# Attention tail rework: later query and output-reload schedule, PE warm-up matmuls, a third weight-staging slot and re-budgeted scratch memory

A Trainium2 kernel in Tile, reviewed for correctness before it was run.

## The reference

~~~python
import math, functools
import jax, jax.numpy as jnp
from jax import lax
import numpy as np
D_MODEL = 1024
BATCH = 1
SEQ = 1024
DEPTH = 2
DEC_BATCH = 8
DEC_SEQ = 16
PAST_LEN = 256
CHUNK = 64
HEAD_DIM = 64
N_A_LAYERS = DEPTH // 2
N_B_LAYERS = DEPTH - N_A_LAYERS
N_HEADS_A = 16
N_KV_A = 4
WINDOW = 128
A_BACK = WINDOW // CHUNK
N_HEADS_B = 16
B_BACK = 8
B_REACH = B_BACK * CHUNK
REL_CLIP = 128
N_BUCKETS = 32
T5_MAX_DIST = 128
D_FF = 2816
CONV_W = 3
LN_EPS = 1e-5
DEEPNORM_ALPHA = (2.0 * DEPTH) ** 0.25
DEEPNORM_BETA = (8.0 * DEPTH) ** -0.25
ATTN_SCALE = HEAD_DIM ** -0.5
NEG_INF = -1e30
kernel_name = 'yoco_streaming_swa_chunkband_encoder'
def layer_norm(x, g, b):
    xf = x.astype(jnp.float32)
    mu = xf.mean(-1, keepdims=True)
    var = jnp.square(xf - mu).mean(-1, keepdims=True)
    y = (xf - mu) * lax.rsqrt(var + LN_EPS)
    return (y * g.astype(jnp.float32) + b.astype(jnp.float32)).astype(x.dtype)
def t5_bias(table, qpos, kpos):
    rel = kpos[None, :] - qpos[:, None]
    nb = N_BUCKETS // 2
    max_exact = nb // 2
    n = jnp.abs(rel)
    large = max_exact + (jnp.log(jnp.maximum(n, 1).astype(jnp.float32) / max_exact)
                         / math.log(T5_MAX_DIST / max_exact) * (nb - max_exact)).astype(jnp.int32)
    large = jnp.minimum(large, nb - 1)
    bucket = jnp.where(rel > 0, nb, 0) + jnp.where(n < max_exact, n, large)
    return jnp.transpose(table[bucket], (2, 0, 1))
def relclip_bias(table, qpos, kpos):
    d = jnp.clip(qpos[:, None] - kpos[None, :], -REL_CLIP, REL_CLIP) + REL_CLIP
    return table[:, d]
def band_attend(q, k, v, qpos, kpos, bias, sinks, n_back):
    B, Lq, H, hd = q.shape
    Lk, KV = k.shape[1], k.shape[2]
    G = H // KV
    qg = q.reshape(B, Lq, KV, G, hd)
    s = jnp.einsum('bqkgd,bskd->bkgqs', qg, k).astype(jnp.float32) * ATTN_SCALE
    s = s + bias.reshape(KV, G, Lq, Lk).astype(jnp.float32)
    qc = qpos // CHUNK
    kc = kpos // CHUNK
    valid = (kpos[None, :] >= 0) & (kc[None, :] <= qc[:, None]) & (kc[None, :] >= qc[:, None] - n_back)
    s = jnp.where(valid, s, NEG_INF)
    if sinks is None:
        p = jax.nn.softmax(s, axis=-1)
    else:
        sink = sinks.astype(jnp.float32).reshape(KV, G, 1, 1)
        m = jnp.maximum(s.max(-1, keepdims=True), sink)
        e = jnp.exp(s - m)
        p = e / (e.sum(-1, keepdims=True) + jnp.exp(sink - m))
    o = jnp.einsum('bkgqs,bskd->bqkgd', p.astype(v.dtype), v)
    return o.reshape(B, Lq, H * hd)
def attn_prompt(q, k, v, n_back, bias_fn, sinks):
    B, S, H, hd = q.shape
    n_chunks = S // CHUNK
    band = (n_back + 1) * CHUNK
    pad = n_back * CHUNK
    kp = jnp.pad(k, ((0, 0), (pad, 0), (0, 0), (0, 0)))
    vp = jnp.pad(v, ((0, 0), (pad, 0), (0, 0), (0, 0)))
    def one_chunk(ci):
        start = ci * CHUNK
        qc = lax.dynamic_slice_in_dim(q, start, CHUNK, axis=1)
        kc = lax.dynamic_slice_in_dim(kp, start, band, axis=1)
        vc = lax.dynamic_slice_in_dim(vp, start, band, axis=1)
        qpos = start + jnp.arange(CHUNK, dtype=jnp.int32)
        kpos = start - pad + jnp.arange(band, dtype=jnp.int32)
        return band_attend(qc, kc, vc, qpos, kpos, bias_fn(qpos, kpos), sinks, n_back)
    o = lax.map(one_chunk, jnp.arange(n_chunks, dtype=jnp.int32))
    return jnp.swapaxes(o, 0, 1).reshape(B, S, H * hd)
def attn_sample(q, k_new, v_new, k_cache, v_cache, n_back, bias_fn, sinks):
    B, T, H, hd = q.shape
    P = k_cache.shape[1]
    k = jnp.concatenate([k_cache.astype(k_new.dtype), k_new], axis=1)
    v = jnp.concatenate([v_cache.astype(v_new.dtype), v_new], axis=1)
    qpos = PAST_LEN + jnp.arange(T, dtype=jnp.int32)
    kpos = PAST_LEN - P + jnp.arange(P + T, dtype=jnp.int32)
    return band_attend(q, k, v, qpos, kpos, bias_fn(qpos, kpos), sinks, n_back)
def conv_ffn(h, prev, w_up, conv_w, conv_b, w_down):
    u = h @ w_up
    B, T, C = u.shape
    if prev is None:
        prev = jnp.zeros((B, CONV_W - 1, C), u.dtype)
    ue = jnp.concatenate([prev.astype(u.dtype), u], axis=1)
    y = conv_b
    for tap in range(CONV_W):
        y = y + conv_w[tap] * ue[:, tap:tap + T]
    a, g = jnp.split(y, 2, axis=-1)
    out = (jax.nn.gelu(g) * a) @ w_down
    return out, ue[:, T:]
def run_group(x, c, cache_a_k, cache_a_v, cache_b_k, cache_b_v, state_conv,
              w_ada, b_ada, ln_g, ln_b, w_qkv_a, w_o_a, sinks_a, t5_table,
              w_ada_kv, b_ada_kv, w_kv_b, w_q_b, w_o_b, relpos_b,
              w_up, conv_w, conv_b, w_down):
    prompt = cache_a_k is None
    B, T, _ = x.shape
    sc = jax.nn.silu(c)
    new_ak, new_av, new_conv = [], [], []
    k_b = v_b = None
    qa = N_HEADS_A * HEAD_DIM
    ka = N_KV_A * HEAD_DIM
    for l in range(DEPTH):
        ada = (sc @ w_ada[l] + b_ada[l])[:, None, :]
        sh_m, sc_m, g_m, sh_f, sc_f, g_f = jnp.split(ada, 6, axis=-1)
        h = x * (1 + sc_m) + sh_m
        if l < N_A_LAYERS:
            qkv = h @ w_qkv_a[l]
            q = qkv[..., :qa].reshape(B, T, N_HEADS_A, HEAD_DIM)
            k = qkv[..., qa:qa + ka].reshape(B, T, N_KV_A, HEAD_DIM)
            v = qkv[..., qa + ka:].reshape(B, T, N_KV_A, HEAD_DIM)
            bias_fn = functools.partial(t5_bias, t5_table)
            if prompt:
                o = attn_prompt(q, k, v, A_BACK, bias_fn, sinks_a[l])
                rows = min(WINDOW, T)
                new_ak.append(k[:, T - rows:])
                new_av.append(v[:, T - rows:])
            else:
                o = attn_sample(q, k, v, cache_a_k[l], cache_a_v[l], A_BACK, bias_fn, sinks_a[l])
                new_ak.append(k)
                new_av.append(v)
            mix = o @ w_o_a[l]
        else:
            j = l - N_A_LAYERS
            q = (h @ w_q_b[j]).reshape(B, T, N_HEADS_B, HEAD_DIM)
            bias_fn = functools.partial(relclip_bias, relpos_b[j])
            if prompt:
                o = attn_prompt(q, k_b, v_b, B_BACK, bias_fn, None)
            else:
                o = attn_sample(q, k_b, v_b, cache_b_k, cache_b_v, B_BACK, bias_fn, None)
            mix = o @ w_o_b[j]
        x = layer_norm(DEEPNORM_ALPHA * x + (1 + g_m) * mix, ln_g[l, 0], ln_b[l, 0])
        h = x * (1 + sc_f) + sh_f
        f, conv_rows = conv_ffn(h, None if prompt else state_conv[l], w_up[l], conv_w[l], conv_b[l], w_down[l])
        new_conv.append(conv_rows)
        x = layer_norm(DEEPNORM_ALPHA * x + (1 + g_f) * f, ln_g[l, 1], ln_b[l, 1])
        if l == N_A_LAYERS - 1:
            ada_kv = (sc @ w_ada_kv + b_ada_kv)[:, None, :]
            sh_kv, sc_kv = jnp.split(ada_kv, 2, axis=-1)
            kv = ((x * (1 + sc_kv) + sh_kv) @ w_kv_b).reshape(B, T, 2, N_HEADS_B, HEAD_DIM)
            k_b = kv[:, :, 0]
            v_b = kv[:, :, 1]
    if prompt:
        rows = min(B_REACH, T)
        b_k_rows = k_b[:, T - rows:]
        b_v_rows = v_b[:, T - rows:]
    else:
        b_k_rows = k_b
        b_v_rows = v_b
    return (x, jnp.stack(new_ak), jnp.stack(new_av), b_k_rows, b_v_rows, jnp.stack(new_conv))
def setup_inputs(seed: int = 0) -> dict:
    key = jax.random.key(seed)
    ks = jax.random.split(key, 32)
    f32 = jnp.float32
    def nrm(k, shape, s):
        return jax.random.normal(k, shape, f32) * s
    a_rows = min(WINDOW, PAST_LEN)
    b_rows = min(B_REACH, PAST_LEN)
    beta = DEEPNORM_BETA
    return {
        'x_prompt': nrm(ks[0], (BATCH, SEQ, D_MODEL), 1.0),
        'x_sample': nrm(ks[1], (DEC_BATCH, DEC_SEQ, D_MODEL), 1.0),
        'c_prompt': nrm(ks[2], (BATCH, D_MODEL), 1.0),
        'c_sample': nrm(ks[3], (DEC_BATCH, D_MODEL), 1.0),
        'cache_a_k': nrm(ks[4], (N_A_LAYERS, DEC_BATCH, a_rows, N_KV_A, HEAD_DIM), 1.0),
        'cache_a_v': nrm(ks[5], (N_A_LAYERS, DEC_BATCH, a_rows, N_KV_A, HEAD_DIM), 1.0),
        'cache_b_k': nrm(ks[6], (DEC_BATCH, b_rows, N_HEADS_B, HEAD_DIM), 1.0),
        'cache_b_v': nrm(ks[7], (DEC_BATCH, b_rows, N_HEADS_B, HEAD_DIM), 1.0),
        'state_conv': nrm(ks[8], (DEPTH, DEC_BATCH, CONV_W - 1, 2 * D_FF), 1.0),
        'w_ada': nrm(ks[9], (DEPTH, D_MODEL, 6 * D_MODEL), 0.1 * D_MODEL ** -0.5),
        'b_ada': nrm(ks[10], (DEPTH, 6 * D_MODEL), 0.02),
        'ln_g': 1.0 + nrm(ks[11], (DEPTH, 2, D_MODEL), 0.02),
        'ln_b': nrm(ks[12], (DEPTH, 2, D_MODEL), 0.02),
        'w_qkv_a': nrm(ks[13], (N_A_LAYERS, D_MODEL, (N_HEADS_A + 2 * N_KV_A) * HEAD_DIM), D_MODEL ** -0.5),
        'w_o_a': nrm(ks[14], (N_A_LAYERS, N_HEADS_A * HEAD_DIM, D_MODEL), beta * (N_HEADS_A * HEAD_DIM) ** -0.5),
        'sinks_a': nrm(ks[15], (N_A_LAYERS, N_HEADS_A), 0.5),
        't5_table': nrm(ks[16], (N_BUCKETS, N_HEADS_A), 0.5),
        'w_ada_kv': nrm(ks[17], (D_MODEL, 2 * D_MODEL), 0.1 * D_MODEL ** -0.5),
        'b_ada_kv': nrm(ks[18], (2 * D_MODEL,), 0.02),
        'w_kv_b': nrm(ks[19], (D_MODEL, 2 * N_HEADS_B * HEAD_DIM), D_MODEL ** -0.5),
        'w_q_b': nrm(ks[20], (N_B_LAYERS, D_MODEL, N_HEADS_B * HEAD_DIM), D_MODEL ** -0.5),
        'w_o_b': nrm(ks[21], (N_B_LAYERS, N_HEADS_B * HEAD_DIM, D_MODEL), beta * (N_HEADS_B * HEAD_DIM) ** -0.5),
        'relpos_b': nrm(ks[22], (N_B_LAYERS, N_HEADS_B, 2 * REL_CLIP + 1), 0.5),
        'w_up': nrm(ks[23], (DEPTH, D_MODEL, 2 * D_FF), D_MODEL ** -0.5),
        'conv_w': nrm(ks[24], (DEPTH, CONV_W, 2 * D_FF), CONV_W ** -0.5),
        'conv_b': nrm(ks[25], (DEPTH, 2 * D_FF), 0.02),
        'w_down': nrm(ks[26], (DEPTH, D_FF, D_MODEL), beta * D_FF ** -0.5),
    }
def reference(x_prompt, x_sample, c_prompt, c_sample, cache_a_k, cache_a_v, cache_b_k, cache_b_v,
              state_conv, w_ada, b_ada, ln_g, ln_b, w_qkv_a, w_o_a, sinks_a, t5_table,
              w_ada_kv, b_ada_kv, w_kv_b, w_q_b, w_o_b, relpos_b, w_up, conv_w, conv_b, w_down):
    weights = (w_ada, b_ada, ln_g, ln_b, w_qkv_a, w_o_a, sinks_a, t5_table,
               w_ada_kv, b_ada_kv, w_kv_b, w_q_b, w_o_b, relpos_b, w_up, conv_w, conv_b, w_down)
    y_prompt, p_ak, p_av, p_bk, p_bv, p_conv = run_group(
        x_prompt, c_prompt, None, None, None, None, None, *weights)
    y_sample, s_ak, s_av, s_bk, s_bv, s_conv = run_group(
        x_sample, c_sample, cache_a_k, cache_a_v, cache_b_k, cache_b_v, state_conv, *weights)
    return (y_prompt, y_sample, p_ak, p_av, p_bk, p_bv, p_conv, s_ak, s_av, s_bk, s_bv, s_conv)
_drawn_inputs = setup_inputs
def setup_inputs(seed=0):
    import zlib
    import numpy as np
    out = dict(_drawn_inputs(seed))
    spreads = {}
    factors = {'sinks_a': 61.937, 'relpos_b': 3.168, 'conv_b': 6.106, 't5_table': 2.885}
    for name, (base, spread) in spreads.items():
        noise = np.random.default_rng([zlib.crc32(name.encode()), seed]).standard_normal(out[name].shape)
        drawn = base * np.exp(spread * noise) if base else spread * noise
        out[name] = __import__('jax').numpy.asarray(drawn.astype(out[name].dtype))
    for name, factor in factors.items():
        out[name] = (out[name] * factor).astype(out[name].dtype)
    return out
~~~

## The kernel before

This version passed the check below.

Parts that the change does not touch are left out, as marked.

~~~python
import math
from contextlib import ExitStack
import numpy as np
import concourse.bass as bass
import concourse.tile as tile
from concourse import mybir
from concourse.masks import make_identity
F32 = mybir.dt.float32
F32R = mybir.dt.float32r
AF = mybir.ActivationFunctionType
ALU = mybir.AluOpType
D = 1024
NT = 9
TOK = 1152
FF = 2816
NFF = 22
BLK = ((0, 384), (384, 384), (768, 384))
ALPHA = 4.0 ** 0.25
SCALE = 0.125
EPS = 1e-5
NP = (10, 6)
SB = ([0, 1, 2, 3], [0, 1, 2, 3])
TB = ([5, 6], [5, 6])
OB = ([7], [7])
LAG = (3, 2)
LW = (1, 1)
VT = (0, 3, 6, 7)
LV = (0, 1, 2, 8, 3, 4, 5, 6, 7)
BGA = 0.8
BGU = 0.6
QAT = {}
for c in range(5):
    QAT[8 * c] = [(c + 1, None)]
    for j, k in enumerate((1, 3, 6)):
        QAT[8 * c + k] = [(c + 1, j)]
QAT.update({40: [(6, None)], 41: [(6, 0)], 43: [(6, 1)], 46: [(6, 2)], 48: [(7, None), (7, 0)], 49: [(7, 1)], 50: [(7, 2)]})
OAT = {51: (0, 1), 52: (2,), 53: (3,), 54: (4,), 55: (5,), 61: (6,)}
ITEMS = [24 + 3 * k for k in range(8)] + [51 + (3 * k) // 2 for k in range(8)]
VA = ()
BIG = 1e30
ORD = (0, 2, 8, 1, 3, 4, 6, 5, 7)
HOME = {0: 0, 8: 1, 2: 2, 1: 3, 3: 4, 4: 0, 6: 2, 5: 3, 7: 4}
GRP = ((0, 1, 2), (3, 4, 5), (6, 7, 8))
P1, P2, P6, P5, P7, P4, P3 = range(7)
NB = 288
UB = 2 + NB
TAIL = (3, 7)
UP = [1, 0] + [j % 2 for j in range(2, NFF)]
class Ring:
    def __init__(self, items):
        self.items = items
        self.i = 0
    def next(self):
        r = self.items[self.i % len(self.items)]
        self.i += 1
        return r
class Arena:
    def __init__(self, t, base=0):
        self.t = t
        self.o = base
    def take(self, n):
        r = self.t[:, self.o : self.o + n]
        self.o += n
        return r
    def ring(self, k, n):
        return Ring([self.take(n) for _ in range(k)])
class Head:
    pass
# ... lines 69 to 74 left out
class Trunk:
    def __init__(self, ctx, tc, I, O):
# ... lines 77 to 81 left out
        mem = ctx.enter_context(tc.tile_pool(name="mem", bufs=1))
        psp = ctx.enter_context(tc.tile_pool(name="psp", bufs=1, space=bass.MemoryType.PSUM))
        dr = ctx.enter_context(tc.tile_pool(name="dr", bufs=1, space=bass.MemoryType.DRAM))
        self.x1p = ctx.enter_context(tc.tile_pool(name="x1p", bufs=1))
        self.x2p = ctx.enter_context(tc.tile_pool(name="x2p", bufs=1))
        HX = mem.tile([128, 22272], F32R, name="HX")
        self.HX = HX
        self.H = HX[:, 0:18432].rearrange("p (t h c n) -> p t h c n", t=NT, h=2, c=8)
        self.X2 = HX[:, 18432:22272]
        NW = 4
        wh = mem.tile([128, NW, 1024], F32R, name="wh")
        wl = mem.tile([128, NW, 1024], F32R, name="wl")
        ws = mem.tile([128, 2, 1024], F32, name="ws")
        self.wslots = [(wh[:, i], wl[:, i]) for i in range(NW)]
        self.wring = Ring(self.wslots)
        fs = [(wh[:, 3, 0:512], wh[:, 3, 512:1024])]
        for i in range(3):
            fs += [(wh[:, i, o : o + 512], wl[:, i, o : o + 512]) for o in (0, 512)]
        fs += [(wl[:, 3, 0:512], wl[:, 3, 512:1024]), (HX[:, 8192:8704], HX[:, 8704:9216])]
        self.fslots = fs
        self.ws = Ring([ws[:, i] for i in range(2)])
        self.NF = 11040
        self.F = mem.tile([128, self.NF], F32, name="F")
        C = mem.tile([128, 1958], F32, name="C")
        ca = Arena(C)
        self.ident = ca.take(128)
        make_identity(nc, self.ident)
        self.adaT = ca.take(1008)
        self.lnT = ca.take(64)
        self.cT = ca.take(256)
        self.gbr = ca.ring(2, 144)
        self.sink = ca.take(18)
        self.sinkH = self.adaT[:, 992:1008]
        self.st = ca.ring(3, 12)
        self.sm = ca.ring(16, 2)
        self.rl = ca.take(128)
        self.PS = psp.tile([128, 8, 512], F32, name="PS")
        R = (256, 1024)
        self.kH = [dr.tile([2, R[l], 1024], F32, name=f"kH{l}") for l in range(2)]
        self.kS = [dr.tile([R[l], 128], F32, name=f"kS{l}") for l in range(2)]
        self.vH = [dr.tile([1024, R[l] // 64, 128], F32, name=f"vH{l}") for l in range(2)]
        self.vS = [dr.tile([128, R[l]], F32, name=f"vS{l}") for l in range(2)]
        self.oN = dr.tile([7, 128, 1024], F32, name="oN")
        self.actD = dr.tile([NFF, 128, TOK], F32, name="actD")
        self.oSD = dr.tile([8, 128, 128], F32, name="oSD")
        self.rD = [dr.tile([16, 1024], F32, name=f"rD{l}") for l in range(2)]
        self.xd = [dr.tile([TOK, D], F32, name=f"xd{i}") for i in range(3)]
        self.zd = dr.tile([TOK, D], F32, name="zd")
        self.hmD = dr.tile([NT, 128, 1024], F32, name="hmD")
        self.gd = dr.tile([4, 9, D], F32, name="gd")
        self.ea = dr.tile([16, 384], F32, name="ea")
        self.eb = dr.tile([16, 768], F32, name="eb")
        self.ska = dr.tile([16, 128 * 384], F32, name="ska")
        self.skb = dr.tile([16, 128 * 768], F32, name="skb")
        self.bg = []
        self.bgacc = 0
        self.items = []
    def bank(self, i):
        return self.PS[:, i]
    def copy(self, eng, out, in_):
        nc = self.nc
        if eng == "a":
            self.lastact = nc.scalar.copy(out, in_).ins
        elif eng == "v":
            nc.vector.tensor_copy(out, in_)
# ... lines 147 to 150 left out
    def split(self, src, hi, lo, eh, el):
        self.copy(eh, hi, src)
        self.eng(el).tensor_sub(lo, src, hi.bitcast(F32))
    def wload(self, src, eh="a", el="p", dst=None, ring=None):
        s = (ring or self.ws).next()
        self.nc.sync.dma_start(s, src)
        h, l = dst or self.wring.next()
# ... lines 158 to 160 left out
    def step(self, n):
        self.bgacc += n
        while self.bgacc >= 1:
# ... lines 164 to 170 left out
            if not self.bg:
                self.bgacc = 0
    def drain(self):
        while self.bg:
            for _ in self.bg.pop(0):
                pass
    def ada(self, gi, bank, ring, row=None):
        nc = self.nc
        ps = self.bank(bank)
# ... lines 180 to 185 left out
        def load_bias(row):
            bsrc = self.I["adab"][gi : gi + 1, :]
            for j in range(4):
                nc.sync.dma_start(
                    row[32 * j : 32 * j + 32, 512:1024].rearrange("p (h c) -> p h c", h=2),
                    bass.AP(bsrc.tensor, bsrc.offset + j * 256, [[0, 32], [1024, 2], [1, 256]]),
                )
        if row is not None:
            load_bias(row)
        for _ in ring.items:
            load()
        yield
        for n in range(16):
            k, hf = divmod(n, 2)
            lead = None
            for j in range(4):
                with ExitStack() as es:
                    if lead is not None:
                        es.enter_context(self.tc.high_priority())
                        es.enter_context(self.tc.issue_after(lead))
                    mm = nc.tensor.matmul(
                        ps[32 * j : 32 * j + 32, hf * 256 : hf * 256 + 256],
                        self.cT[:, k * 32 : k * 32 + 32],
                        w[n][:, j * 256 : j * 256 + 256],
                        start=n == 0,
                        stop=n == 15,
                        tile_position=(0, 32 * j),
                        skip_group_check=True,
                    )
                if gi and lead is None:
                    lead = mm.ins
            load()
            yield
        if row is None:
            row = ring.next()
            load_bias(row)
# ... lines 222 to 224 left out
        gate = {1: (0, 0), 2: (1, 1), 5: (2, 0), 6: (3, 1)}.get(gi)
        if gate is not None:
            g, h = gate
            nc.gpsimd.tensor_scalar_add(row[:, 512:768], row[:, h * 256 : h * 256 + 256], 1.0)
# ... lines 229 to 237 left out
    def affine(self, gi, v0, ln=None, e="p"):
        E = self.eng(e)
        t = self.gbr.next()
        G, B = t[:, 0:72], t[:, 72:144]
        sh = self.adaT[:, v0[0] * 72 : v0[0] * 72 + 72]
        sc = self.adaT[:, v0[1] * 72 : v0[1] * 72 + 72]
        E.tensor_scalar_add(G, sc, 1.0)
        if ln is None:
            E.tensor_copy(B, sh)
        else:
            g = self.lnT[:, ln * 16 : ln * 16 + 8].unsqueeze(2).to_broadcast([128, 8, 9])
            b = self.lnT[:, ln * 16 + 8 : ln * 16 + 16].unsqueeze(2).to_broadcast([128, 8, 9])
            G3 = G.rearrange("p (c r) -> p c r", r=9)
            B3 = B.rearrange("p (c r) -> p c r", r=9)
# ... lines 252 to 259 left out
    def mmT(self, w, out, s0, n):
        out = self.tiles(out[:, 0:n])
        i = 0
        for a, p in ((1, 0), (0, 1), (0, 0)):
            for k in range(8):
                self.nc.tensor.matmul(
                    out, w[a][:, k * 128 : k * 128 + 128], self.Hx(p, k, s0, n), start=i == 0, stop=i == 23
                )
                i += 1
    def mmX(self, out, t0, ws, kn, n):
        H = self.H
        i = 0
        for j, w in enumerate(ws):
            for p, a in ((1, 0), (0, 1), (0, 0)):
                for k in range(kn):
                    self.nc.tensor.matmul(
                        out[:, 0:n],
                        H[:, t0 // 128, p, j * kn + k, :],
# ... lines 278 to 282 left out
    def kproj(self, l, c, w, banks, tmp):
# ... lines 284 to 286 left out
        for bi, (s0, n) in enumerate(BLK):
# ... lines 288 to 299 left out
            if a < s0 + n:
                nc.scalar.copy(t[:, a - s0 : n], ps[:, a - s0 : n])
                nc.sync.dma_start(
                    self.O[("ka", "kb")[l]][rows, a - o0 : s0 + n - o0], t[:, a - s0 : n]
                )
            if n > m:
# ... lines 306 to 330 left out
    def attention(self, l, wk):
        nc, I = self.nc, self.I
        back = (1, 4)[l]
        W = (back + 1) * 128
        P0 = (128, 256)[l]
        KS = P0 + 16
        self.X1 = self.x1p.tile([128, 9216], F32R, name=f"x1att{l}", tag="x1")
        self.G = self.x2p.tile([128, 2304], F32, name=f"gatt{l}", tag="x2b")
        xa = Arena(self.X1)
        khi = [xa.take(1024) for _ in range(2)]
        klo = [xa.take(1024), self.wslots[3][1]]
        vst = [xa.take(1024).rearrange("p (k d) -> p k d", d=128) for _ in range(2)]
        qst = [[xa.take(1024) for _ in range(2)] for _ in range(2)]
        def qs(c, a, r, t0, n):
            if c == 7:
                return self.H[r, t0 // 128 : (t0 + n) // 128, a, 7, :]
            return self.tiles(qst[c % 2][a][r, t0 : t0 + n])
        x2 = Arena(self.X2)
        pts = [(x2.take(512), x2.take(512)) for _ in range(3)]
        pts += [(w[:, 0:512], w[:, 512:1024]) for w in (*self.wslots[2], self.wslots[3][0])]
        pts = Ring(pts)
        ga = Arena(self.G)
        rb, olo = ga.take(512), ga.take(256)
        fa = Arena(self.F)
        sKt = fa.take(2176)
        sV = ga.take(1536)
        on = fa.take(1024)
        sb = fa.ring(2, 272)
        sK = Ring([sKt[:, 0:1088], sKt[:, 1088:2176]])
        qbd = fa.take(2048).rearrange("p (c s a q) -> p c s a q", c=8, s=8, a=2)
        pall = fa.take(NP[l] * W)
        pring = Ring([pall[:, i * W : (i + 1) * W] for i in range(NP[l])])
        bias = fa.ring(2, W)
        sa = fa if l == 0 else Arena(self.adaT[:, 0:720])
        pTs = sa.take(384)
        osm, rl = fa.take(128), self.rl
        if l == 0:
            one = fa.take(1024)
            self.bg = [self.ada(g, 4, Ring([one])) for g in (1, 2)]
        L = sa.take(128)
        M = sa.take(128) if l == 0 else None
        ost = Ring([sV[:, 1024:1536]]) if l == 0 else sa.ring(2, 64)
        assert fa.o <= self.NF, fa.o
        sbk = Ring(list(SB[l]))
        tbk = Ring(TB[l])
        obk = Ring(OB[l])
        E = self.ska if l == 0 else self.skb
        EW = 384 if l == 0 else 768
        HS = 128 * EW
        kH, kS, vH, vS = self.kH[l], self.kS[l], self.vH[l], self.vS[l]
        nc.gpsimd.memset(qbd[0:64, :, :, 1, :], 0.0)
        nc.gpsimd.memset(qbd[64:128, :, :, 0, :], 0.0)
        def head_of(c, a):
            return 8 * (c // 4) + 4 * a + c % 4 if l == 0 else 2 * c + a
        kvb = Ring(list(SB[l]))
        ka = Arena(self.F, (9504, 0)[l])
        kvt = Ring([(self.X2[:, i * 768 : i * 768 + 768], ka.take(384)) for i in (0, 3, 1, 4)])
        if l == 0:
            for c in range(2):
                self.kproj(l, c, wk[c], kvb, kvt)
        self.vproj(l, 0, kvb, kvt)
        if l == 0:
            self.skew(0)
        else:
            zr = ka.ring(2, 1024)
            for c in range(8):
                self.kproj(1, c, self.wload(I["wk1"][c]), kvb, kvt)
                self.rescale(c, zr)
            self.rescale(8, zr)
            for q in range(1, 4):
                self.vproj(1, q, kvb, kvt)
            self.load_hm(Ring([pall[:, i * 1024 : i * 1024 + 1024] for i in range(3)]), self.affine(4, (8, 9), 1))
        self.wring = Ring(self.wslots[0:2])
        sbt = []
        base = E[0:1, :]
        for p in range(2):
            t = sb.next()[:, 0:KS]
            o0 = base.offset + 8 * p * HS + (127 if l == 0 else 383)
            if l:
                nc.sync.dma_start(t, bass.AP(base.tensor, o0, [[HS, 8], [EW - 1, 16], [1, KS]]))
            else:
                for j in range(4):
                    nc.sync.dma_start(
                        t[32 * j : 32 * j + 32, :],
                        bass.AP(base.tensor, o0 + j * HS, [[4 * HS, 2], [EW - 1, 16], [1, KS]]),
                    )
            sbt.append(t)
# ... lines 418 to 426 left out
        def qblock(c, bi, w):
# ... lines 428 to 431 left out
            if n > m:
                for a in range(2):
                    r = slice(64 * a, 64 * a + 64)
                    nc.scalar.activation(
                        qbd[r, c, :, a, :],
                        ps[r, m:n].rearrange("p (s q) -> p s q", q=16),
                        AF.Copy,
                        scale=-SCALE,
                    )
            for a in range(2):
# ... lines 442 to 444 left out
                src = self.tiles(ps[r, 0:m])
                nc.scalar.activation(hi, src, AF.Copy, scale=-SCALE)
                nc.vector.scalar_tensor_tensor(
                    qs(c, a, o, s0, m), src, -SCALE, hi.bitcast(F32), op0=ALU.mult, op1=ALU.subtract
# ... lines 449 to 452 left out
        def softmax(pieces, p, n, sink, nm, rs):
            init = 3.0e38 if sink is None else sink
            for ps, b, c0, w in pieces:
                nc.vector.tensor_tensor_reduce(
                    out=p[:, c0 : c0 + w], in0=ps, in1=b, scale=1.0, scalar=init, op0=ALU.add, op1=ALU.min, accum_out=nm
                )
                init = nm
            nc.scalar.activation(p[:, 0:n], p[:, 0:n], AF.Exp, bias=nm, scale=-1.0, accum_out=rs)
        def scores(x):
            c, a, g = x.head.c, x.head.a, x.g
            hh = 2 * c + a
            h = head_of(c, a)
            if g == 0:
                x.head.b = bias.next()
                nc.sync.dma_start(x.head.b, bass.AP(base.tensor, base.offset + h * HS + 127, [[EW - 1, 128], [1, W]]))
                nc.gpsimd.memset(x.head.b[0:64, W - 64 : W], BIG)
                nc.gpsimd.memset(x.head.b[64:128, 0:64], BIG)
            x.p = []
            for qi in (2 * g, 2 * g + 1):
# ... lines 472 to 478 left out
                for w in widths:
# ... lines 480 to 483 left out
                    kc = slice(k0 * 128 + c0, k0 * 128 + c0 + w)
                    kw = {"skip_group_check": True} if l == 0 else {}
                    with ExitStack() as es:
                        if not first:
                            es.enter_context(self.tc.issue_after(lead))
                        mm = nc.tensor.matmul(o, q, khi[a][:, kc], start=first, stop=False, **kw)
                    if first:
                        lead = mm.ins
                    nc.tensor.matmul(o, q, klo[a][:, kc], start=False, stop=True, **kw)
                    pieces.append((o, x.head.b[:, bo + c0 : bo + c0 + w], c0, w))
                    c0 += w
                i = hh * 8 + qi
                nm = M[:, i : i + 1] if l == 0 else self.sm.next()[:, 0:1]
                softmax(pieces, p, n, self.sink[:, h : h + 1] if l == 0 else None, nm, L[:, i : i + 1])
                x.p.append((p, k0))
        def weigh(x):
# ... lines 500 to 503 left out
            for kt in sorted(who, key=lambda k: -len(who[k])):
                for i in who[kt]:
                    x.pos.setdefault(kt, []).append((i, len(blocks)))
                    blocks.append((kt, i))
            x.pt = []
            for b0 in range(0, len(blocks), 4):
                t = self.bank(tbk.next())
                bl = blocks[b0 : b0 + 4]
                for m, (kt, i) in enumerate(bl):
                    p, k0 = x.p[i]
                    nc.tensor.transpose(
                        t[:, m * 128 : m * 128 + 128], p[:, (kt - k0) * 128 : (kt - k0) * 128 + 128], self.ident
                    )
                w = len(bl) * 128
                ph, pl = pts.next()
                nc.scalar.copy(ph[:, 0:w], t[:, 0:w])
                nc.vector.tensor_sub(pl[:, 0:w], t[:, 0:w], ph[:, 0:w].bitcast(F32))
                x.pt.append((pl, ph))
        def values(x):
            c, a, g = x.head.c, x.head.a, x.g
            ob = self.bank(obk.next())
            order = list(x.pos)
            cnt = 0
            for kt in order:
                i0, m0 = x.pos[kt][0]
                w = len(x.pos[kt]) * 128
                for pp in x.pt[m0 // 4]:
                    m1 = (m0 % 4) * 128
                    nc.tensor.matmul(
                        ob[:, i0 * 128 : i0 * 128 + w],
                        vst[a][:, kt, :],
                        pp[:, m1 : m1 + w],
                        start=cnt == 0,
                        stop=cnt == 2 * len(order) - 1,
                        skip_group_check=True,
                    )
                    cnt += 1
            r = slice(64 * a, 64 * a + 64)
            q = slice(g * 256, g * 256 + 256)
            nc.scalar.copy(olo[0:64, :], ob[64:128, 0:256])
            nc.vector.tensor_add(on[r, q], ob[0:64, 0:256], olo[0:64, :])
            if g % 2:
                normalise(c, a, g // 2)
        def sums(x):
            hh = 2 * x.head.c + x.head.a
            cs = slice(hh * 8 + 2 * x.g - 2, hh * 8 + 2 * x.g + 2)
            if l == 0:
                nc.scalar.activation(M[:, cs], M[:, cs], AF.Exp, bias=self.sinkH[:, hh : hh + 1])
                nc.vector.tensor_add(L[:, cs], L[:, cs], M[:, cs])
            nc.vector.reciprocal(L[:, cs], L[:, cs])
            t = self.bank(tbk.next())
            nc.tensor.transpose(t[0:4, 0:128], L[:, cs], self.ident)
            nc.vector.tensor_copy(rl[0:4, :], t[0:4, 0:128])
            q0 = (x.g // 2) * 512
            nc.sync.dma_start(self.rD[l][hh, q0 : q0 + 512].rearrange("(g q) -> g q", q=128), rl[0:4, :])
        def normalise(c, a, h):
            r = slice(64 * a, 64 * a + 64)
            q = slice(h * 512, h * 512 + 512)
            src = self.rD[l][2 * c + a : 2 * c + a + 1, q]
            st = nc.sync.dma_start(rb[r, :], bass.AP(src.tensor, src.offset, [[0, 64], [1, 512]]))
            self.lastdma = st.ins
            last = (c, a, h) == (7, 1, 1)
            self.eng("v" if last else "p").tensor_mul(on[r, q], on[r, q], rb[r, :])
            if c < 7:
                nc.sync.dma_start(self.oN[c, r, q], on[r, q])
            elif a:
                self.split(self.tiles(on[:, q]), self.Hx(0, 7, h * 512, 512), self.Hx(1, 7, h * 512, 512), "a", "v")
        def oload(c):
            s = self.ws.next()
            nc.sync.dma_start(s, self.oN[c])
            self.split(self.tiles(s), self.Hx(0, c, 0, 1024), self.Hx(1, c, 0, 1024), "a", "p")
        def item_load(x):
            p, s = x.p, x.s
            if l == 0:
                k3 = sKt[:, 0:1152].rearrange("p (s k) -> p s k", k=KS)
                vn = sKt[0:16, 1152:2176].rearrange("q (s d) -> q s d", d=128)
                v3 = sV[:, 0:1024].rearrange("p (s d) -> p s d", d=128)
                if s == 0:
# ... lines 582 to 589 left out
            else:
                k3 = sK.next().rearrange("p (c k) -> p c k", k=KS)
                nc.sync.dma_start(k3[:, :, 0:P0], I["ckB"][s, :, 4 * p : 4 * p + 4, :])
                nc.sync.dma_start(
# ... lines 594 to 603 left out
        def item_scores(x):
            item_load(x)
            p, s = x.p, x.s
            S = self.bank(sbk.next())
            for j in range(4):
                nc.tensor.matmul(
                    S[32 * j : 32 * j + 32, 0:KS],
                    qbd[:, 4 * p + j, s, :, :].rearrange("p a q -> p (a q)"),
                    x.k[j],
                    start=True,
                    stop=True,
                    tile_position=(0, 32 * j),
                )
# ... lines 617 to 619 left out
            x.rs = rs
            sink = self.sink[:, 16 + p : 17 + p] if l == 0 else None
            softmax([(S[:, 0:KS], sbt[p], 0, KS)], x.pp, KS, sink, nm, rs)
            if l == 0:
                e = self.sm.next()[:, 0:1]
                nc.scalar.activation(e, sink, AF.Exp, bias=nm, scale=-1.0)
                nc.vector.tensor_add(rs, rs, e)
            nc.vector.reciprocal(rs, rs)
        nk = P0 // 128
        kts = [(i * 128, 128) for i in range(nk)] + [(P0, 16)]
        def item_weigh(x):
            t = self.bank(tbk.next())
            for i, (k0, n) in enumerate(kts):
                nc.tensor.transpose(t[0:n, i * 128 : i * 128 + 128], x.pp[:, k0 : k0 + n], self.ident)
            nc.vector.tensor_copy(pTs[:, 0 : nk * 128], t[:, 0 : nk * 128])
            nc.vector.tensor_copy(pTs[0:16, nk * 128 : nk * 128 + 128], t[0:16, nk * 128 : nk * 128 + 128])
        def item_values(x):
            p, s = x.p, x.s
            ob = self.bank(obk.next())
            for i, (k0, n) in enumerate(kts):
                for j in range(4):
                    nc.tensor.matmul(
                        ob[32 * j : 32 * j + 32, 0:128],
                        pTs[0:n, i * 128 + 32 * j : i * 128 + 32 * j + 32],
                        x.v[i][j] if n == 128 else x.vn[j],
# ... lines 645 to 647 left out
                    )
            nc.vector.tensor_scalar_mul(osm, ob[:, 0:128], x.rs)
        def item_out(x):
            p, s = x.p, x.s
            t2 = self.bank(tbk.next())
            nc.tensor.transpose(t2[:, 0:128], osm, self.ident)
            if l == 0:
                if s == 0:
# ... lines 656 to 673 left out
        for c in range(8):
            for a in range(2):
                head = Head()
                head.c, head.a = c, a
                work += [Pair(head, g) for g in range(4)]
        def finish(i):
            x = work[i]
            values(x)
            if x.g == 3:
                c, a = x.head.c, x.head.a
                if l == 1 and c < 7:
                    kload(c + 1, a)
                elif l == 0 and c == 3:
                    kload(1, a)
        for a in range(2):
            kload(0, a)
        qload(0)
        for bi in range(3):
            qblock(0, bi, qw[0])
        items = [item(p, s) for p in range(2) for s in range(8)]
        steps = []
        for i, x in enumerate(work):
            scores(x)
            if i and work[i - 1].g % 2:
                sums(work[i - 1])
            for c, bi in QAT.get(i, ()):
                if bi is None:
                    qload(c)
                else:
                    qblock(c, bi, qw[c])
            if i >= lw:
                weigh(work[i - lw])
            if i >= lag:
                finish(i - lag)
            self.step(BGA)
            if not self.bg and len(sbk.items) == 4:
                sbk.items = [0, 1, 2, 3, 4]
            for _ in range(ITEMS.count(i)):
                steps += items.pop(0)
            for _ in range(min(len(steps), 1 + (len(steps) > 4) + (len(steps) > 8))):
                steps.pop(0)()
            for c in OAT.get(i, ()):
                oload(c)
        assert not items
        for f in steps:
            f()
# ... lines 720 to 730 left out
    def load_hm(self, ring, aff):
        nc = self.nc
        G, B = aff
        for t in range(NT):
# ... lines 735 to 737 left out
            if t < 8:
                for c in range(8):
                    nc.scalar.activation(s3[:, c, :], s3[:, c, :], AF.Identity, bias=B[:, c, 0:1], scale=G[:, c, 0:1])
            else:
                self.sample_affine(s3, s3, G, B, 0, 8, "v")
            self.split(s3, self.H[:, t, 0], self.H[:, t, 1], "a", "v")
    def ln_gate(self, l, i, smp):
        g = self.gd[2 * l + i]
        if smp:
            self.nc.sync.dma_start(self.gateS, bass.AP(g.tensor, g.offset + D, [[D, 8], [0, 16], [1, D]]))
        else:
            self.nc.sync.dma_start(self.gateP, bass.AP(g.tensor, g.offset, [[0, 128], [1, D]]))
    def ln_row(self, l, i, b, t):
        s = self.I["ln"][(2 * l + i) * 2 + b : (2 * l + i) * 2 + b + 1, :]
        self.nc.sync.dma_start(t, bass.AP(s.tensor, s.offset, [[0, 128], [1, D]]))
    def rsqrt(self, r, v):
        nc = self.nc
# ... lines 755 to 771 left out
    def norm_last(self, t, x, s, ydst, junk):
# ... lines 773 to 782 left out
        else:
            nc.vector.tensor_mul(m, s, r)
            nc.scalar.activation(x, x, AF.Identity, bias=m, scale=r)
            nc.gpsimd.tensor_mul(x, x, self.lng)
            nc.vector.tensor_add(x, x, self.lnb)
        nc.sync.dma_start(ydst[t * 128 : t * 128 + 128, :], x)
    def norm_tail(self, t, x, xdst, aff, tb, h3, save=False):
# ... lines 790 to 793 left out
        G, B = aff
        for hf in range(2):
            ps = self.bank(tb.next())
            for c in range(4):
                nc.tensor.transpose(
                    ps[:, c * 128 : c * 128 + 128], x[:, (hf * 4 + c) * 128 : (hf * 4 + c) * 128 + 128], self.ident
                )
            if t < 8:
                for c in range(4):
                    cc = hf * 4 + c
                    src = ps[:, c * 128 : c * 128 + 128]
                    if save and cc in VA:
                        nc.vector.tensor_scalar(
                            h3[:, cc, :], src, G[:, cc, 0:1], B[:, cc, 0:1], op0=ALU.mult, op1=ALU.add
                        )
                    else:
                        nc.scalar.activation(h3[:, cc, :], src, AF.Identity, bias=B[:, cc, 0:1], scale=G[:, cc, 0:1])
            else:
                self.sample_affine(h3[:, hf * 4 : hf * 4 + 4, :], self.tiles(ps), G, B, hf * 4, 4, "v")
# ... lines 813 to 818 left out
    def sample_affine(self, dst, src, G, B, c0, nc_, e):
        E = self.eng(e)
        d4 = dst.rearrange("p c (s q) -> p c s q", q=16)
        s4 = src.rearrange("p c (s q) -> p c s q", q=16)
        for c in range(nc_):
            g = G[:, c0 + c, 1:9].unsqueeze(2).to_broadcast([128, 8, 16])
            b = B[:, c0 + c, 1:9].unsqueeze(2).to_broadcast([128, 8, 16])
            E.tensor_mul(d4[:, c], s4[:, c], g)
            E.tensor_add(d4[:, c], d4[:, c], b)
    def residual(self, t, xsrc, ring=None):
        x = (ring or self.xring).next()
        self.nc.sync.dma_start(x, xsrc[t * 128 : t * 128 + 128, :])
        return x
    def out_proj(self, l, xsrc, xdst, aff):
        nc, I, H = self.nc, self.I, self.H
        wo = I[("wo0", "wo1")[l]]
        X1 = self.X1
        loc = ((5120, 6144), (7168, 8192), (0, 2048), (3072, 1024))
        loc = [tuple(X1[:, o : o + 1024] for o in p) for p in loc]
        loc = self.wslots[0:2] + loc + [self.wslots[2], (X1[:, 4096:5120], self.wslots[3][1])]
        w = [self.wload(wo[i // 4, i % 4], el="ppppvvvv"[i], dst=d) for i, d in enumerate(loc)]
        w0, w1 = w[0:4], w[4:8]
        F = self.F
        self.G = self.x2p.tile([128, 2304], F32R, name=f"gup{l}", tag="x2b")
        self.gateS, tmp, self.gateP = (F[:, i * 1024 : i * 1024 + 1024] for i in range(3))
        xring = Ring([F[:, 4096:5120], F[:, 3072:4096]])
        hb = [F[:, 5120 + i * 1024 : 6144 + i * 1024].rearrange("p (c t) -> p c t", t=128) for i in range(5)]
        with self.tc.issue_after(self.lastdma):
            self.ln_gate(l, 0, False)
            self.ln_gate(l, 0, True)
        mb = Ring([0, 1, 2, 3])
        tb = Ring([4, 5, 6, 7])
        tr = Ring([tmp[:, 0:512], tmp[:, 512:1024]])
        def half(t, x, hf):
            ps = self.bank(mb.next())
            self.mmX(ps, t * 128, (w0, w1)[hf], 2, 512)
            cs = slice(hf * 512, hf * 512 + 512)
            gate = self.gateP if t < 8 else self.gateS
            v = tr.next()
            nc.vector.tensor_mul(v, ps, gate[:, cs])
            nc.vector.scalar_tensor_tensor(x[:, cs], x[:, cs], ALPHA, v, op0=ALU.mult, op1=ALU.add)
        def pair(ts, between=None):
            xs = [(t, self.residual(t, xsrc, xring)) for t in ts]
            for t, x in xs:
                half(t, x, 0)
            if between:
                between()
            for t, x in xs:
                half(t, x, 1)
                self.norm_tail(t, x, xdst, aff, tb, hb[HOME[t]])
        HX = self.HX
        pair(ORD[0:2])
        for t in ORD[2:7]:
            if t == 8:
                s3 = hb[HOME[8]]
                nc.sync.dma_start(s3, self.oSD.rearrange("c p t -> p c t"))
                self.split(s3, H[:, t, 0], H[:, t, 1], "a", "v")
            x = self.residual(t, xsrc, xring)
            half(t, x, 0)
            half(t, x, 1)
            self.norm_tail(t, x, xdst, aff, tb, hb[HOME[t]])
            if t == 8:
                rest = [self.forms(0, hb, "p", i) for i in (0, 1)]
            elif t == 3:
                rest.append(self.forms(0, hb, "p", 2))
                for f in rest:
                    f()
        first = [self.fslots[8], self.fslots[0]]
        first += [(HX[:, o : o + 512], HX[:, o + 512 : o + 1024]) for o in (9216, 12288, 13312)]
        self.fring = Ring(first + self.fslots[1:8])
        self.wtmp = Ring([F[:, 10240:10752]])
        self.first = self.prep(l, 0, 5)
        pair(ORD[7:], lambda: self.first.extend(self.first.pop()()))
        self.fring = Ring(self.fslots[3:8] + [self.fslots[0], self.fslots[8]] + self.fslots[1:3])
        self.late = [self.forms(1, hb, "v", i) for i in range(3)]
    def prep(self, l, j, n=7):
        raw = []
        for gg in range(2):
            s = self.ws.next()
            self.nc.sync.dma_start(s, self.I["wup"][l, j + 22 * gg])
            raw.append(s)
# ... lines 900 to 941 left out
    def forms(self, q, hb, e, i):
        E = self.eng(e)
        h8 = hb[HOME[8]]
        a, b = ((0, 2), (4, 6))[q] if i == 0 else ((1, 3), (5, 7))[q]
        ha, oa, hx, ob, c0, n = (
            (hb[HOME[a]], 0, hb[HOME[b]], 0, 0, 128),
            (h8, 64 * q, h8, 64 * q + 32, 256, 32),
            (hb[HOME[a]], 0, hb[HOME[b]], 0, 128, 128),
        )[i]
        a, b = slice(oa, oa + n), slice(ob, ob + n)
        b11, b21 = ha[:, 0:4, a], ha[:, 4:8, a]
        b12, b22 = hx[:, 0:4, b], hx[:, 4:8, b]
# ... lines 954 to 972 left out
    def up_phase(self, l):
        nc, I, O, F = self.nc, self.I, self.O, self.F
        U = [
# ... lines 976 to 982 left out
        E = F[:, 8720:9424]
# ... lines 984 to 988 left out
        def mm(out, w, q, f, start):
            i = 0
            for a, p in ((1, 0), (0, 1), (0, 0)):
                x = self.form(q, f, p)
                for k in range(4):
# ... lines 994 to 1001 left out
                    i += 1
        def unit(j, qs, w, after={}, step=False):
            u0, u1 = [[x[:, b, 2:UB] for b in range(4)] for x in U[UP[j]]]
            for f in range(7):
# ... lines 1006 to 1109 left out
    def down_phase(self, l, xsrc, xdst, affs):
# ... lines 1111 to 1122 left out
        x1 = self.x1p.tile([128, 9216], F32, name=f"x1dn{l}", tag="x1")
# ... lines 1124 to 1129 left out
        def mm(w, h, t, i, j):
            for hf in range(2):
                ps = self.bank(2 * i + hf)
                for k, (p, q) in enumerate(((1, 0), (0, 1), (0, 0))):
# ... lines 1134 to 1140 left out
                    )
        def drain(i, t, row):
            sm = self.sm.next()
            gate = self.gateP if t < 8 else self.gateS
# ... lines 1145 to 1238 left out
    def first_h(self, aff, xs):
        nc = self.nc
        G, B = aff
# ... lines 1242 to 1253 left out
    def build(self):
# ... lines 1255 to 1263 left out
        x1 = self.x1p.tile([128, 9216], F32, name="x1in", tag="x1")
# ... lines 1265 to 1282 left out
OUTS = {
# ... lines 1284 to 1303 left out
def layout(x):
# ... lines 1305 to 1352 left out
    z["sinkH"] = c(np.tile(sk[ho], (128, 1)))
# ... lines 1354 to 1375 left out
def kernel(**inputs):
# ... lines 1377 to 1381 left out
    I = {
        k: nc.dram_tensor(f"in_{k}_dram", v.shape, mybir.dt.from_np(v.dtype), kind="ExternalInput").ap()
        for k, v in z.items()
    }
    O = {k: nc.dram_tensor(f"out_{k}_dram", s, F32, kind="ExternalOutput").ap() for k, s in OUTS.items()}
# ... lines 1387 to 1391 left out
~~~

## The change

The change keeps TensorE busy and fed at the end of attention and into the output projection. From work item 50, `values` issues four throwaway matmuls on a small zero tile `Wm`, written to unused columns of the output bank. The chunk-7 query blocks 0 and 1 and the `oload` calls of chunks 0 to 5 move later, and the first `pair` of the output projection is held behind the last value matmul. A third weight-staging slot comes from the finished `one` buffer (layer 0) or the second half of `sKt` (layer 1), and `F` gives up 112 columns to pay for `Wm`.

~~~diff
--- before.py
+++ after.py
@@ -32,10 +32,11 @@
 for c in range(5):
     QAT[8 * c] = [(c + 1, None)]
     for j, k in enumerate((1, 3, 6)):
         QAT[8 * c + k] = [(c + 1, j)]
-QAT.update({40: [(6, None)], 41: [(6, 0)], 43: [(6, 1)], 46: [(6, 2)], 48: [(7, None), (7, 0)], 49: [(7, 1)], 50: [(7, 2)]})
-OAT = {51: (0, 1), 52: (2,), 53: (3,), 54: (4,), 55: (5,), 61: (6,)}
+QAT.update({40: [(6, None)], 41: [(6, 0)], 43: [(6, 1)], 46: [(6, 2)], 47: [(7, None)], 49: [(7, 2)], 51: [(7, 0)], 54: [(7, 1)]})
+OAT = {55: (0, 1), 56: (2,), 57: (3,), 58: (4,), 59: (5,), 61: (6,)}
+WARM = 50
 ITEMS = [24 + 3 * k for k in range(8)] + [51 + (3 * k) // 2 for k in range(8)]
 VA = ()
 BIG = 1e30
 ORD = (0, 2, 8, 1, 3, 4, 6, 5, 7)
@@ -99,10 +100,12 @@
             fs += [(wh[:, i, o : o + 512], wl[:, i, o : o + 512]) for o in (0, 512)]
         fs += [(wl[:, 3, 0:512], wl[:, 3, 512:1024]), (HX[:, 8192:8704], HX[:, 8704:9216])]
         self.fslots = fs
         self.ws = Ring([ws[:, i] for i in range(2)])
-        self.NF = 11040
+        self.NF = 10928
         self.F = mem.tile([128, self.NF], F32, name="F")
+        self.Wm = mem.tile([128, 112], F32R, name="Wm")
+        nc.scalar.activation(self.Wm, self.F[:, 0:112], AF.Copy, scale=0.0)
         C = mem.tile([128, 1958], F32, name="C")
         ca = Arena(C)
         self.ident = ca.take(128)
         make_identity(nc, self.ident)
@@ -355,19 +358,22 @@
         sKt = fa.take(2176)
         sV = ga.take(1536)
         on = fa.take(1024)
         sb = fa.ring(2, 272)
-        sK = Ring([sKt[:, 0:1088], sKt[:, 1088:2176]])
+        sK = Ring([sKt[:, 0:1088]])
         qbd = fa.take(2048).rearrange("p (c s a q) -> p c s a q", c=8, s=8, a=2)
         pall = fa.take(NP[l] * W)
         pring = Ring([pall[:, i * W : (i + 1) * W] for i in range(NP[l])])
         bias = fa.ring(2, W)
         sa = fa if l == 0 else Arena(self.adaT[:, 0:720])
         pTs = sa.take(384)
-        osm, rl = fa.take(128), self.rl
+        osm, rl = (self.cT[:, 0:128] if l else fa.take(128)), self.rl
         if l == 0:
             one = fa.take(1024)
+            stage = one
             self.bg = [self.ada(g, 4, Ring([one])) for g in (1, 2)]
+        else:
+            stage = sKt[:, 1088:2112]
         L = sa.take(128)
         M = sa.take(128) if l == 0 else None
         ost = Ring([sV[:, 1024:1536]]) if l == 0 else sa.ring(2, 64)
         assert fa.o <= self.NF, fa.o
@@ -382,9 +388,9 @@
         nc.gpsimd.memset(qbd[64:128, :, :, 0, :], 0.0)
         def head_of(c, a):
             return 8 * (c // 4) + 4 * a + c % 4 if l == 0 else 2 * c + a
         kvb = Ring(list(SB[l]))
-        ka = Arena(self.F, (9504, 0)[l])
+        ka = Arena(self.F, (9344, 0)[l])
         kvt = Ring([(self.X2[:, i * 768 : i * 768 + 768], ka.take(384)) for i in (0, 3, 1, 4)])
         if l == 0:
             for c in range(2):
                 self.kproj(l, c, wk[c], kvb, kvt)
@@ -521,23 +527,34 @@
                 x.pt.append((pl, ph))
         def values(x):
             c, a, g = x.head.c, x.head.a, x.g
             ob = self.bank(obk.next())
+            if self.warm:
+                for _ in range(4):
+                    nc.tensor.matmul(
+                        ob[0:112, 256:480].rearrange("p (a n) -> p a n", a=2),
+                        self.Wm,
+                        self.Wm.unsqueeze(1).to_broadcast([128, 2, 112]),
+                        start=True,
+                        stop=True,
+                        skip_group_check=True,
+                    )
             order = list(x.pos)
             cnt = 0
             for kt in order:
                 i0, m0 = x.pos[kt][0]
                 w = len(x.pos[kt]) * 128
                 for pp in x.pt[m0 // 4]:
                     m1 = (m0 % 4) * 128
-                    nc.tensor.matmul(
+                    last = nc.tensor.matmul(
                         ob[:, i0 * 128 : i0 * 128 + w],
                         vst[a][:, kt, :],
                         pp[:, m1 : m1 + w],
                         start=cnt == 0,
                         stop=cnt == 2 * len(order) - 1,
                         skip_group_check=True,
                     )
+                    self.lastval = last.ins
                     cnt += 1
             r = slice(64 * a, 64 * a + 64)
             q = slice(g * 256, g * 256 + 256)
             nc.scalar.copy(olo[0:64, :], ob[64:128, 0:256])
@@ -691,9 +708,16 @@
         for bi in range(3):
             qblock(0, bi, qw[0])
         items = [item(p, s) for p in range(2) for s in range(8)]
         steps = []
+        self.warm = False
+        if l:
+            self.ws = Ring([*self.ws.items, stage])
         for i, x in enumerate(work):
+            self.warm = i >= WARM
+            if l == 0 and i == 53:
+                self.drain()
+                self.ws = Ring([*self.ws.items, stage])
             scores(x)
             if i and work[i - 1].g % 2:
                 sums(work[i - 1])
             for c, bi in QAT.get(i, ()):
@@ -837,8 +861,9 @@
         loc = [tuple(X1[:, o : o + 1024] for o in p) for p in loc]
         loc = self.wslots[0:2] + loc + [self.wslots[2], (X1[:, 4096:5120], self.wslots[3][1])]
         w = [self.wload(wo[i // 4, i % 4], el="ppppvvvv"[i], dst=d) for i, d in enumerate(loc)]
         w0, w1 = w[0:4], w[4:8]
+        self.ws = Ring(self.ws.items[0:2])
         F = self.F
         self.G = self.x2p.tile([128, 2304], F32R, name=f"gup{l}", tag="x2b")
         self.gateS, tmp, self.gateP = (F[:, i * 1024 : i * 1024 + 1024] for i in range(3))
         xring = Ring([F[:, 4096:5120], F[:, 3072:4096]])
@@ -866,9 +891,10 @@
             for t, x in xs:
                 half(t, x, 1)
                 self.norm_tail(t, x, xdst, aff, tb, hb[HOME[t]])
         HX = self.HX
-        pair(ORD[0:2])
+        with self.tc.issue_after(self.lastval):
+            pair(ORD[0:2])
         for t in ORD[2:7]:
             if t == 8:
                 s3 = hb[HOME[8]]
                 nc.sync.dma_start(s3, self.oSD.rearrange("c p t -> p c t"))
~~~

## The check

The check is the build for the chip, then a run in the instruction-level simulator with its race detector on. The run must end, and the outputs must be finite and agree with the reference within bounds. The ways it can end:

A. it passes
B. a data race: two accesses to the same memory (SBUF, PSUM or DRAM) that nothing orders, a PSUM bank conflict among them
C. a semaphore race: a wait that different increments can meet, or an increment or clear that is not ordered with a wait and can change what the wait sees
D. deadlock or hang: instructions wait on each other for ever, whether the build finds the cycle, the simulator stops, or the run times out
E. NaN or inf turns up in an output or on the way
F. wrong values: finite, but they differ from the reference by more than the check allows
G. a read of memory that was never written or still holds another tile's data, or an access out of bounds
H. the build refuses the kernel: no space, an operand or instruction that the hardware rules do not allow, or a check of the builder such as low-precision accumulation
I. the chip stops the program with an error

## The review, before the run

**Initialising `Wm` (least trusted).** The new line is `nc.scalar.activation(self.Wm, self.F[:, 0:112], AF.Copy, scale=0.0)`.
- `self.F = mem.tile(...)` stands two lines above it, and nothing writes `F` in between. `make_identity` writes `self.ident`, in tile `C`, and comes later.
- This is therefore the first access to `F`, and it is a read. No write to `F` stands before it in code order, so the read has no producer to wait for.
- In the simulator, never-written bytes hold NaN. The Trainium skill's "ScalarE: Activation LUTs" page says the engine computes `func(scale * in + bias)`, a real multiply-add. NaN times 0.0 is NaN, so `scale=0.0` does not clear anything.
- Using `self.ident` as the source after `make_identity`, or a memset source, would have been sound.

**Where the NaN would travel.** `Wm` is both operands of the warm matmuls, which write `ob[0:112, 256:480]`. The pair path reads only `ob[64:128, 0:256]` and `ob[0:64, 0:256]`, and `item_values` reads `ob[:, 0:128]`. The outputs would stay clean. The version survives only if neither the build nor the simulator objects to the read or to NaN in intermediate values.

**Warm matmul shapes and PSUM.**
- `Wm` gives K=128 and M=112. The broadcast moving operand has 2×112=224 columns, matching 256:480 within one 512-column bank.
- The "PSUM — Partial Sum Buffer" page says a starting matmul clears the bank's written-bits. The warm matmuls precede the real group, whose first matmul has `start=cnt == 0`, so no open sum is lost.
- Bank 7 reuse is ordered by Tile's dependencies.

**Scratch budget, NF=10928.**
- Layer 0: 2176+1024+544+2048+2560+512+384+128+1024+128+128 = 10656.
- Layer 1: 2176+1024+544+2048+3840+1280 = 10912, with `osm` moved out. Both satisfy the assert.
- `ka` in layer 0 covers 9344 to 10880. It overlaps 32 columns of `osm`, which is used only later.
- `F` plus `Wm` is 11040 columns, as before. `wtmp` ends at 10752. The hidden slices of `up_phase` cannot be checked here.

**`osm` in `cT` for layer 1.** `cT` is read by `ada`. Layer 1 attention queues no `ada`, and its output projection already needs those results, so `cT` should be dead. This assumes the hidden code drains `bg`.

**Third staging slot.**
- Layer 0: `self.drain()` at i=53 finishes both generators before `one` joins `ws`.
- Layer 1: `sK` now uses only 0:1088 and `stage` uses 1088:2112, so they are disjoint. One `sK` buffer suffices because `item_scores` loads and consumes it in the same call.
- `out_proj` trims the ring to two after its eight loads. Later reuse through `tmp` or `hb` lies in the same tile `F`, so it is tracked.

**Query schedule.**
- `qload(7)` at 47 reuses the slot of c=5, whose last block was at 38.
- Block (7,2) at 49 fills `qbd[:, 7]` before the first p=1 item at 51.
- Blocks (7,0) and (7,1) at 51 and 54 precede the c=7 scores at 56. Each block overwrites only its own tokens in chunk 7.
- The last query read of `H`, at 54, comes before the first `oload` at 55. `oload(6)` at 61 follows the last c=6 `finish`, at 58 or 57.

**Deadlock.** `self.lastval` is the last value matmul, traced before `pair(ORD[0:2])`. The added PE edges point forward in program order, so no cycle appears.

**Races and numerics.** No manual semaphores are added, and every reused region is a view of a tracked tile. The real arithmetic is unchanged.

The remaining doubt is how the uninitialised read is reported: as such, as NaN on the way, as a build refusal, or not at all.

A 0.17, B 0.02, C 0.01, D 0.03, E 0.25, F 0.03, G 0.43, H 0.05, I 0.01

Forecast: G.

## The result

The version read memory that it had not written, or went out of bounds.

~~~text
RuntimeError: Attempt to read data for sbuf tensor F_73 (id: 10) accessed memory that's uninitialized
~~~

## The repair

A later version passed the same check. Against the failing version:

~~~diff
--- before.py
+++ after.py
@@ -98,23 +98,23 @@
         fs = [(wh[:, 3, 0:512], wh[:, 3, 512:1024])]
         for i in range(3):
             fs += [(wh[:, i, o : o + 512], wl[:, i, o : o + 512]) for o in (0, 512)]
         fs += [(wl[:, 3, 0:512], wl[:, 3, 512:1024]), (HX[:, 8192:8704], HX[:, 8704:9216])]
         self.fslots = fs
         self.ws = Ring([ws[:, i] for i in range(2)])
         self.NF = 10928
         self.F = mem.tile([128, self.NF], F32, name="F")
         self.Wm = mem.tile([128, 112], F32R, name="Wm")
-        nc.scalar.activation(self.Wm, self.F[:, 0:112], AF.Copy, scale=0.0)
         C = mem.tile([128, 1958], F32, name="C")
         ca = Arena(C)
         self.ident = ca.take(128)
         make_identity(nc, self.ident)
+        nc.scalar.activation(self.Wm, self.ident[:, 0:112], AF.Copy, scale=0.0)
         self.adaT = ca.take(1008)
         self.lnT = ca.take(64)
         self.cT = ca.take(256)
         self.gbr = ca.ring(2, 144)
         self.sink = ca.take(18)
         self.sinkH = self.adaT[:, 992:1008]
         self.st = ca.ring(3, 12)
         self.sm = ca.ring(16, 2)
         self.rl = ca.take(128)
~~~

## Which parts matter

Each of these was run through the same check:

- only the part of the repair at lines 107 to 107 (from `nc.scalar.activation(self.Wm, self.F[:, 0:112], AF.Copy, scale=0.0)`) of the failing version: was refused by the build ("  line 1412, in kernel: with tile.TileContext(nc, schedule_with_timeline_sim=True) as tc:")
- only the part of the repair at lines 112 to 112 (from `self.adaT = ca.take(1008)`) of the failing version: read memory that it had not written, or went out of bounds, as before

## Why

The fault is one line in the constructor:

`nc.scalar.activation(self.Wm, self.F[:, 0:112], AF.Copy, scale=0.0)`

It is meant to fill the warm-up operand `Wm` with zeros. Its source is the first 112 columns of `F`, and `self.F = mem.tile([128, self.NF], F32, name="F")` stands only two lines above it. Between the two, only `Wm` is created. No DMA, memset or engine instruction has written any byte of `F`, so this activation is the first access to the tile and it is a read.

Tile orders a read after the writes it has already recorded. Here none exists, so the read waits for nothing. Later writes to `F` come afterwards in code order and cannot serve as its producer. The build accepted the kernel. The simulator then ran the activation, found unwritten bytes and stopped with `Attempt to read data for sbuf tensor F_73 (id: 10) accessed memory that's uninitialized`. The tensor it names is `F`, not `Wm`.

`scale=0.0` makes the wanted result independent of finite source values, but the engine still fetches the source. The read alone triggers the check. The multiply does not clear NaN either, because NaN times zero is NaN.

The repair has two edits, and the part runs show that neither suffices alone.

- With only the added activation from `self.ident[:, 0:112]`, the old line stays and still reads `F`. That run failed as before. Giving `Wm` a good writer does not help while the bad read remains.
- With only the old activation deleted, the read of `F` is gone, but so is the only printed write to `Wm`. The warm matmuls in `values` still use `Wm` as both operands. The build refused this at the `with tile.TileContext(...)` line. That fits a tile that is read but never written, since a tile gets its slot at its first write. The text shown stops before any reason, so this remains an inference.

Together, the deletion removes the unwritten read and the addition supplies the zeros. The new line stands after `make_identity(nc, self.ident)`, so its source has a writer that Tile orders before it. The identity holds finite values, so scaling by zero gives real zeros. This cures the fault rather than hiding it from the check: no instruction reads unwritten bytes to make `Wm`, and its content is defined.

The rest of the change has no part in the failure. The query and output schedule, the third staging slot, `osm` in `cT`, the warm matmul shapes and the `lastval` edge all stand unaltered in the version that passed.

The evidence does not settle whether the NaN in `Wm` would have been reported later, had the simulator allowed the read. Filling `Wm` by a memset was not run.

## On a chip

On a chip the read would return whatever bytes SBUF held: finite values become zero, while NaN or infinity could leave NaN in `Wm`, given the multiply-add that the Trainium skill's "ScalarE: Activation LUTs" page describes. By the printed code the warm matmuls write only `ob[0:112, 256:480]`, and the value paths read only columns 0 to 255, so wrong outputs look unlikely. This rests on that page and the code; nothing was run on a chip.

## The review in hindsight

The review found the fault and chose the right letter. The deciding step was to look for a writer of `F` before its first use: "This is therefore the first access to `F`, and it is a read." It then declined to let `scale=0.0` excuse the read. Its suggested source, "`self.ident` as the source after `make_identity`", is what the repair uses.

It also followed the possible NaN through `Wm` to columns 256:480 and judged that the outputs would stay clean. That argued against a fault seen only at the outputs and left the read itself as the likelier report. The 0.25 for E was a fair hedge.

One side remark is incomplete. It says `ka` "overlaps 32 columns of `osm`". By its own sums `ka` covers 9344 to 10880, and `one`, `L` and `M` follow `osm` up to 10656, so `ka` overlaps those as well. This has no bearing on the result: the passing version keeps the same layout.

## What to carry to other kernels

When a change adds a constant tile, check that the source of the instruction that fills it was itself written earlier in code order, even if a zero scale seems to make its value irrelevant. Multiplying a float source by zero does not stop the read, and it does not clear NaN. Take the source from a tile already initialised, and keep a writer for every tile that later instructions read: here the build refused the version whose only fill had been deleted.
